# A change to a kernel

A Trainium2 kernel in raw Bass. Each change is traced through the code before it is run; then its result is given, and at the end why.

## The inputs

From the reference program:

~~~python
D_MODEL = 2048
BATCH = 1
SEQ = 256
DEPTH = 1
DEC_BATCH = 8
DEC_SEQ = 1
PAST_LEN = 2048
PAGE_SIZE = 128
EPS = 1e-6
MIX_WIDTH = D_MODEL
GLA_WIDTH = MIX_WIDTH // 2
GDN_WIDTH = MIX_WIDTH - GLA_WIDTH
GLA_HEADS = 4
GLA_DV = GLA_WIDTH // GLA_HEADS
GLA_DK = GLA_DV // 2
GLA_KW = GLA_HEADS * GLA_DK
GLA_GATE_RANK = 16
GLA_GATE_TEMP = 16.0
GDN_HEADS = 8
GDN_DV = GDN_WIDTH // GDN_HEADS
GDN_DK = GDN_DV
GDN_KW = GDN_HEADS * GDN_DK
GDN_VW = GDN_HEADS * GDN_DV
GDN_CONV_DIM = 2 * GDN_KW + GDN_VW
CONV_W = 4
CHUNK = 64
N_MEM = 256
XA_HEADS = 4
XA_HD = D_MODEL // XA_HEADS
D_FF = ((8 * D_MODEL + 767) // 768) * 256
IN_SIZES = (GLA_KW, GLA_KW, GLA_WIDTH, GLA_WIDTH, GLA_GATE_RANK, GDN_CONV_DIM, GDN_VW, GDN_HEADS, GDN_HEADS)
IN_COLS = sum(IN_SIZES)
kernel_name = "hybrid_gla_gdn_memory_decoder"
~~~

The reference program's inputs, by name, type and shape:

~~~text
x_prompt: float32 [1, 256, 2048]
x_sample: float32 [8, 1, 2048]
mem_prompt: float32 [1, 256, 2048]
cache_mem_k: float32 [1, 8, 256, 4, 512]
cache_mem_v: float32 [1, 8, 256, 4, 512]
state_gla: float32 [1, 8, 4, 128, 256]
state_gdn: float32 [1, 8, 8, 128, 128]
state_conv: float32 [1, 8, 3, 3072]
g_mix: float32 [1, 2048]
w_in: float32 [1, 2048, 7200]
gla_w_gate2: float32 [1, 16, 512]
gla_b_gate: float32 [1, 512]
gla_g_out: float32 [1, 256]
gdn_conv_w: float32 [1, 4, 3072]
gdn_a_log: float32 [1, 8]
gdn_dt_bias: float32 [1, 8]
gdn_g_out: float32 [1, 128]
w_out: float32 [1, 2048, 2048]
g_xattn: float32 [1, 2048]
g_mem: float32 [1, 2048]
xa_w_q: float32 [1, 2048, 2048]
xa_w_k: float32 [1, 2048, 2048]
xa_w_v: float32 [1, 2048, 2048]
xa_w_o: float32 [1, 2048, 2048]
g_ffn: float32 [1, 2048]
ffn_w_gate: float32 [1, 2048, 5632]
ffn_w_up: float32 [1, 2048, 5632]
ffn_w_down: float32 [1, 5632, 2048]
g_final: float32 [2048]
~~~

## The kernel

This version passes the check below. Parts that the changes do not touch are left out, as marked.

~~~python
from contextlib import ExitStack
import concourse.bass as bass
from concourse import mybir
F32 = mybir.dt.float32
R32 = mybir.dt.float32r
U32 = mybir.dt.uint32
ACT = mybir.ActivationFunctionType
ALU = mybir.AluOpType
AX_X = mybir.AxisListType.X
ds = bass.ds
P = 128
D = 2048
KT = D // P
T = 256
NB = 8
TT = T + NB
NC = T // P
EPS = 1e-6
GH, GDK, GDV = 4, 128, 256
HB = 8
RANK = 16
CT = 3 * HB
# ... lines 23 to 30 left out
XH, XD = 4, 512
NM = 256
DFF = 5632
HALF_K = DFF // 2 // P
DK_ = HALF_K // 2
GAIN_MIX, GAIN_X, GAIN_MEM, GAIN_FFN, GAIN_FINAL, GAIN_GATE_B, GAIN_GLA, GAIN_GDN = 0, 16, 32, 48, 64, 80, 84, 86
# ... lines 37 to 42 stand in the diff
BOTH = (6, 4)
LAST_U = (6, 7, 4, 5)
UNIT_CREDIT = 2
LO_CREDIT = 4
# ... lines 47 to 53 left out
        self.name, self.slots, self.k, self.s0, self.u0, self.t0 = name, slots, k, s0, u0, t0
        self.down = k == DK_
        self.wide = name in ("mem_k", "mem_v")
        self.loops = slots // 2
        self.narrow = self.down or name == "gu1"
        self.per = 2 if self.down else 4
        self.cols = TT
# ... lines 61 to 72 left out
def build(nc, a, o):
    PH = plan()
    LAST = PH["dn1"]
    with ExitStack() as ctx:
# ... lines 77 to 81 left out
        def place(name, shape, dt, at=None):
            n = 4
            for d in shape[1:]:
                n *= d
            if at is None:
                at = Here.at
                Here.at += (n + 31) // 32 * 32
            return nc.alloc_sbuf_tensor_at(name, shape, dt, offset=at)
        cols = place("cols", [P, 87], F32)
# ... lines 91 to 93 left out
        ones = place("ones", [P, P], F32)
# ... lines 95 to 97 left out
        consts = place("consts", [P, 2], F32)
# ... lines 99 to 108 left out
        raw = place("raw", [P, 2, KT, 256], F32)
        C0 = Here.at
        w_hi = [place(f"w_hi{b}", [P, KT, P], R32) for b in range(2)]
        w_lo = [place(f"w_lo{b}", [P, KT, P], R32) for b in range(2)]
# ... lines 113 to 115 left out
        M0 = Here.at
        cv = place("cv", [P, CT, TT], F32)
        gla = place("gla", [P, 32, TT], F32)
# ... lines 119 to 131 left out
        UNIT = 16 * P * 4
# ... lines 133 to 150 left out
        ges = place("ges", [P, GH, NB], F32, CONVW0)
        gqe = place("gqe", [P, GH * NB, GH * NB], F32, C0)
        grow = place("grow", [GH * NB, GDV], F32, C0 + 4096)
        gkq = place("gkq", [P, GH, NB], F32, G0 + 256)
# ... lines 155 to 161 stand in the diff
        QK = place("QK", [P, 16, P], F32, C0 + 5 * UNIT)
        ktok = place("ktok", [P, 16, P], F32, C0 + 6 * UNIT)
        vb = place("vb", [P, 16, P], F32, C0 + 7 * UNIT)
        rlen = place("rlen", [P, 16, TT], F32, B0 - 8 * TT)
        bst = place("bst", [P, NB, HB, P], F32, RAW0)
        maskc = place("maskc", [P, 4, BW], F32, SQ0)
        diag = place("diag", [P, P], F32, SQ0 + 512)
        Ld = place("Ld", [P, 16, P], F32, C0 + UNIT)
        Yc = place("Yc", [P, 16, BW], F32, B0 + 8192)
        Tc = place("Tc", [P, 16, BW], F32, B0 + 10240)
        EG = place("EG", [P, HB, P], F32, B0)
        kbg = place("kbg", [P, HB, P], F32, B0 + 4096)
        nw = place("nw", [P, HB, P], F32, B0 + 8192)
        bs1 = place("bs1", [P, HB, P], F32, B0 + 12288)
# ... lines 176 to 193 stand in the diff
        q = place("q", [P, KT, TT], F32, Q0)
        kT = place("kT", [P, KT, NM], F32, Q0 + 4 * KT * TT)
        vm = place("vm", [P, 2, D], F32, Q0 + 4 * KT * (TT + NM))
        mrows = place("mrows", [P, 2, D], F32, Q0 + 4 * KT * (TT + NM))
        R1 = Q0 + 4 * KT * (TT + NM) + 8 * D
        pick_row = place("pick_row", [P, NB], R32, R1)
        q_hi = place("q_hi", [P, XH, 4, 2, NB], R32, SSQ0)
# ... lines 201 to 224 left out
        ps = ctx.enter_context(nc.psum_tensor("ps", [P, 8, 512], F32))
        W4 = 4
        raw_landed = [sem(f"raw_landed{b}") for b in range(2)]
        hi_split = sem("hi_split")
        lo_split = sem("lo_split")
        units_done = sem("units_done")
        acc_free = sem("acc_free")
# ... lines 232 to 261 left out
        gla_gated = sem("gla_gated")
        o_gated = sem("o_gated")
        o_hi = sem("o_hi")
# ... lines 265 to 312 left out
        def load(sp, ph, i, j):
            s = ph.s0 + 2 * i + j
            r = (ph.s0 + j) % 2
            sp.wait_ge(lo_split, 2 * s + 1)
# ... lines 317 to 326 left out
            elif ph.down:
                k0 = (HALF_K if ph.name == "dn1" else 0) + j * DK_
# ... lines 329 to 335 left out
            for dst, src in parts:
                sp.dma_start(dst, src).then_inc(raw_landed[r], 16)
        def unit_of(ph, i, u):
            s = ph.s0 + u // 2
            return s % 2, 32 * (s // 2 + i + 1), u % 2, (ph.u0 + u) % 2, ph.u0 + 4 * i + u
        def split_hi(act, ph, i, u):
            r, landed, half, b, n = unit_of(ph, i, u)
            act.wait_ge(raw_landed[r], landed)
            act.wait_ge(units_done, n + 1)
            act.activation(w_part(ph, w_hi[b]), raw_part(ph, r, half), ACT.Copy)\
               .then_inc(hi_split, 1)
        def split_lo(dve, ph, i, u):
            r, landed, half, b, n = unit_of(ph, i, u)
            dve.wait_ge(hi_split, n + 1)
            dve.tensor_tensor(w_part(ph, w_lo[b]), raw_part(ph, r, half), w_part(ph, w_hi[b]), ALU.subtract)\
               .then_inc(lo_split, 1)
        def products(pe, ph, i, u, hi, lo, k0=0):
# ... lines 353 to 356 left out
            if first:
                pe.wait_ge(acc_free, t + (3 if ph.narrow else 1))
            pe.wait_ge(lo_split, n + 1 + LO_CREDIT)
            kk = k0 + (DK_ * (u // 2) if ph.down else 0)
            for k in range(ph.k):
                for m, (w, v) in enumerate(((w_lo, hi), (w_hi, lo), (w_hi, hi))):
                    mm = pe.matmul(ps[:, acc(ph, u), 0:ph.cols], w[b][:, k, :], v[:, kk + k, 0:ph.cols],
# ... lines 364 to 369 stand in the diff
            b, n = (ph.u0 + u) % 2, ph.u0 + 4 * g + u
            t = ph.t0 + 2 * g
            if u == 0:
                pe.wait_ge(acc_free, t + 2)
            pe.wait_ge(lo_split, n + 1 + LO_CREDIT)
            hi, lo = wide(w_hi[b][:, :, :]), wide(w_lo[b][:, :, :])
# ... lines 376 to 381 left out
            mm.then_inc(units_done, 1)
# ... lines 383 to 391 left out
        def acc(ph, u):
            return (ph.t0 + (u % 2 if ph.down else u)) % 4
        def phase_pe(pe, ph, hi, lo):
            with pe.Fori(0, ph.loops) as i:
                for u in range(4):
                    products(pe, ph, i, u, hi, lo)
        N = {}
        for name in ("turned scalars prep gla_pre gla_exp gla_lvl gla_scored gla_picked gla_turned "
# ... lines 400 to 406 stand in the diff
                     "gla_eexp gla_la gla_bgate").split():
            N[name] = sem(name)
        def W(eng, name, n):
            eng.wait_ge(N[name], n)
        def tile_wait(eng, ph, i, u):
            eng.wait_ge(units_done, ph.u0 + 4 * i + u + 1 + UNIT_CREDIT)
        def out_of(ph, u):
            return ps[:, acc(ph, u), 0:ph.cols]
        def dve_take(dve):
            R = rstd[:, :]
            def residual(ph, i, u, base, gain):
                n = i * 2 + (u - 2) if ph.down else i * 4 + u
                tile_wait(dve, ph, i, u)
                dve.tensor_tensor(x[:, ds(n, 1), :], x[:, ds(n, 1), :], out_of(ph, u), ALU.add).then_inc(x_ready, 1)
                dve.wait_ge(x_ready, n + base + KT + 1)
                if gain is not None:
                    g = cols[:, ds(n + gain, 1)]
                    dve.tensor_scalar(act_hi[:, ds(n, 1), :], x[:, ds(n, 1), :], g, None, ALU.mult).then_inc(x_split, 1)
                    dve.wait_ge(x_split, n + base + 1)
                    dve.scalar_tensor_tensor(out=act_lo[:, ds(n, 1), :], in0=x[:, ds(n, 1), :], scalar=g,
                                             in1=act_hi[:, ds(n, 1), :], op0=ALU.mult, op1=ALU.subtract)\
                       .then_inc(acc_free, 1)
            def scaled(dst, r):
                def f(ph, i, u):
                    tile_wait(dve, ph, i, u)
                    dve.tensor_tensor(dst[:, ds(i * 4 + u, 1), 0:ph.cols], out_of(ph, u), r, ALU.mult)\
                       .then_inc(acc_free, 1)
                return f
            def gdn(ph, i, u):
# ... lines 436 to 439 left out
                dve.tensor_tensor(pre[:, b, 3:3 + TT], out_of(ph, u), R, ALU.mult).then_inc(acc_free, 1)
                dve.wait_ge(acc_free, ph.t0 + n + 1 + ACC_CREDIT)
# ... lines 442 to 453 left out
            def gate_up(half):
                def f(ph, i, u):
# ... lines 456 to 459 left out
                    if u % 2 == 0:
                        dve.tensor_tensor(g_s[:, b, :], out_of(ph, u), R, ALU.mult).then_inc(acc_free, 1)
                        return
                    dve.tensor_tensor(u_s[:, b, :], out_of(ph, u), R, ALU.mult).then_inc(acc_free, 1)
                    dve.wait_ge(gate_act, c + 1)
                    dve.wait_ge(acc_free, ph.t0 + 4 * i + u + 1 + ACC_CREDIT)
# ... lines 466 to 472 left out
            def down(last):
                def f(ph, i, u):
# ... lines 475 to 479 left out
                    ins.then_inc(acc_free, 1)
# ... lines 481 to 488 left out
        def heads_of(bank):
            return ps[:, bank, :].rearrange("p (u t) -> p u t", u=4)
# ... lines 491 to 494 left out
        def _(sp):
# ... lines 496 to 519 left out
            sp.wait_ge(units_done, PH["w_out"].u0 + UNIT_CREDIT)
# ... lines 521 to 527 left out
            sp.dma_start(new_rows[0:NB, :], gvrow[:, :]).then_inc(new_rows_kept, 16)
            sp.wait_ge(lo_split, PH["w_out"].u0 + LO_CREDIT)
            sp.dma_start(bst[:, :, :, :], a["state_gdn"][0].rearrange("b h k v -> k b h v")).then_inc(N["bst_landed"], 16)
            W(sp, "gla_out", 3)
            sp.dma_start(o["gla_p"][0, 0].rearrange("h k v -> k h v"), gsf[:, :, :]).then_inc(N["state_out"], 16)
# ... lines 533 to 539 stand in the diff
            def rest(name, first):
                ph = PH[name]
                if first:
                    with sp.Fori(1, ph.loops) as i:
# ... lines 544 to 555 left out
            def piece_in(p):
# ... lines 557 to 559 left out
                elif p < EARLY_PIECES + RING:
                    sp.wait_ge(units_done, PH["mem_k"].u0 + UNIT_CREDIT)
# ... lines 562 to 565 left out
                dst, landed, _ = piece_at(p)
# ... lines 567 to 571 left out
                sp.dma_start(dst[:, :, :], part.rearrange("(m p) d -> p m d", p=P)).then_inc(landed, 16)
# ... lines 573 to 609 left out
        def _(pool):
# ... lines 611 to 654 left out
            def taken(ph):
                return lambda n: pool.wait_ge(acc_free, n + ph.t0 + 1 + ACC_CREDIT)
            squares(1, lambda n: pool.wait_ge(x_ready, n + 1), x, TT)
            pool.wait_ge(acc_free, PH["w_out"].t0 + ACC_CREDIT)
# ... lines 659 to 669 left out
            for m in range(2):
                for s in range(2):
                    ins = pool.tensor_copy(sqk[:, m:NB:2, 16 * m + s:16 * m + s + 34 * HB - 33:34],
                                           cv[:, 8 * s:8 * s + 8, T + m:TT:2].rearrange("p h b -> p b h"))
# ... lines 674 to 679 stand in the diff
                                   diag[:, :].unsqueeze(1).broadcast_to([P, 4, P]), ALU.mult).then_inc(N["gdn_bt"], 1)
            W(pool, "y_done", 4 * (SQUARE_LEVELS - 1) + 1)
            for g in range(4):
                v = QK[:, 4 * g:4 * g + 4, :]
                pool.tensor_tensor(v, v, tri[:, :].unsqueeze(1).broadcast_to([P, 4, P]), ALU.mult)\
                    .then_inc(N["gdn_qkm"], 1)
            squares(2, taken(PH["w_out"]), x, TT)
# ... lines 687 to 698 left out
        def _(pe):
            def turn(dst, src):
                return pe.transpose(dst, src, ident[0:src.shape[0], 0:src.shape[0]])
            def sum_squares(k, width):
                pe.wait_ge(ssq_ready, KT * k)
                pe.matmul(ps[:, 7, 0:width], ones[:, :], ssq[:, 0:width], start=True, stop=True).then_inc(sum_ready, 1)
# ... lines 705 to 734 left out
            pe.wait_ge(acc_free, PH["w_out"].t0 + ACC_CREDIT)
# ... lines 736 to 824 left out
            def pairs(g):
                b0 = 4 * (g % 2)
# ... lines 827 to 842 left out
            pe.wait_ge(N["bst_landed"], 16)
# ... lines 844 to 861 left out
            def sample_rows():
# ... lines 863 to 869 left out
                pe.matmul(ps[:, 1, 2 * 64:3 * 64], ones[:, :], skq[:, :, :].rearrange("p b h -> p (b h)"),
                          start=True, stop=True).then_inc(N["gdn_sbc"], 1)
# ... lines 872 to 901 left out
            def both(g):
# ... lines 903 to 905 left out
                b0 = BOTH[g % 2]
# ... lines 907 to 941 left out
            W(pe, "gdn_kbg", 3)
            W(pe, "gdn_qkm", 5)
            for g in range(2):
                for n in range(4):
# ... lines 946 to 987 stand in the diff
                if h:
                    W(pe, "s_dot", (10, 18, 26)[h - 1] - 6 + 1 + 2)
                for d in range(4):
                    mm = turn(ps[0:2 * NB, 6, d * P:(d + 1) * P], q_both[:, h, d, :, :].rearrange("p m b -> p (m b)"))
                mm.then_inc(q_turned, 1)
            def spread_query(n):
                W(pe, "s_dot", n + 1)
                if n in (0, 6, 14, 22):
                    pe.wait_ge(q_kept, (0, 6, 14, 22).index(n) + 1)
# ... lines 997 to 1118 left out
        MX, SUM, REC, MSUM, MRSTD = range(5)
        SCALE = XD ** -0.5
        @block.scalar
        def _(act):
            def split(ph, i, u):
                split_hi(act, ph, i, u)
            def rms(k, width, n):
                act.wait_ge(sum_ready, k)
                act_link(act, act.activation(rstd[:, 0:width], ps[:, 7, 0:width], ACT.Ln, scale=1.0 / n,
                                             bias=consts[:, 0:1]))
                act.activation(rstd[:, 0:width], rstd[:, 0:width], ACT.Exp, scale=-0.5).then_inc(rstd_ready, 1)
            def none(ph, i, u):
# ... lines 1131 to 1143 left out
            def output_gate(t0):
                def f(ph, i, u):
                    act.wait_ge(acc_free, ph.t0 + 4 * i + u + 1 + ACC_CREDIT)
                    v = gla[:, ds(i * 4 + (16 + t0 + u), 1), :]
                    act.activation(v, v, ACT.Silu).then_inc(N["silu_g"], 1)
                return f
            def gate_take(ph, i, u):
                if u % 2 == 0:
                    act.wait_ge(acc_free, ph.t0 + 4 * i + u + 1 + ACC_CREDIT)
# ... lines 1153 to 1201 left out
            def run(name, take, nxt, before=None):
                ph = PH[name]
                with act.Fori(0, ph.loops - 1) as i:
                    for u in range(4):
                        if before is not None:
                            before(i, u)
                        split(ph, i, u + 2) if u < 2 else split(ph, i + 1, u - 2)
                        take(ph, i, u)
                i = ph.loops - 1
                for u in range(4):
                    if before is not None:
                        before(i, u)
                    if u < 2:
                        split(ph, i, u + 2)
                    elif nxt is not None:
                        split(PH[nxt], 0, u - 2)
                    take(ph, i, u)
# ... lines 1219 to 1228 left out
            act.activation(rlen[:, :, :], rlen[:, :, :], ACT.Exp, scale=-0.5).then_inc(N["gdn_ln"], 1)
# ... lines 1230 to 1238 left out
            for g, rows in enumerate((3 * CT, 4 * CT, 4 * CT)):
                act.activation(tails[0:rows, g, :], ps[0:rows, 1, g * P:(g + 1) * P], ACT.Copy).then_inc(N["tails_copied"], 1)
            W(act, "gla_dec", 1)
            act_link(act, act.activation(gaz[:, :, :], gaz[:, :, :], ACT.Exp, scale=-1.0))
            act.activation(sm(SP_), sm(SP_), ACT.Ln, bias=c1).then_inc(N["scalars"], 1)
            act.activation(gaz[:, :, :], gaz[:, :, :], ACT.Ln, bias=c1).then_inc(N["gla_exp"], 1)
            W(act, "gdn_scal", 1)
            act.activation(sm(EG1), sm(GC), ACT.Exp)
            act.activation(sm(KD), sm(GD), ACT.Exp)
            act.activation(sm(EGL), sm(GL), ACT.Exp).then_inc(N["gdn_scal"], 1)
# ... lines 1249 to 1254 stand in the diff
                    W(act, "gla_turned", 1)
                    W(act, "gla_bgate", 1)
                    for c in range(NC):
                        for m in range(2):
                            act.activation(gvt[:, c, m * 512:(m + 1) * 512], ps[:, 4 + 2 * c + m, :], ACT.Copy)\
# ... lines 1260 to 1265 left out
            for m in range(2):
                act.activation(gkdt[:, 4 * m:4 * m + 4, :], heads_of(m), ACT.Copy).then_inc(N["gla_tok"], 1)
            for m in range(2):
                act.activation(gvrow[:, m * 512:(m + 1) * 512], ps[0:NB, 2 + m, :], ACT.Copy).then_inc(N["gla_tok"], 1)
# ... lines 1270 to 1275 left out
            for g in range(4):
                W(act, "gdn_turned", g + 1)
                act.activation(ktok[:, 4 * g:4 * g + 4, :], heads_of(2 * (g % 2)), ACT.Copy).then_inc(N["gdn_ktok"], 1)
            W(act, "gla_smm", NB)
            act.activation(grow[:, :], ps[0:GH * NB, 5, 0:GDV], ACT.Copy).then_inc(rows_copied, 1)
# ... lines 1281 to 1286 left out
            def sum_taken(t):
                W(act, "norm_sum", t + 1)
                act.activation(nsq[:, 2 * t + 1, :], ps[:, 5, 0:TT], ACT.Copy).then_inc(N["norm_rb"], 1)
            decay_exps(0)
            act.wait_ge(gla_done, 1)
            act.activation(nsq, gla[:, 0:8, :], ACT.Square).then_inc(N["norm_sq"], 1)
# ... lines 1293 to 1301 left out
            act.activation(rstd_gla, rstd_gla, ACT.Ln, bias=consts[:, 0:1], scale=1.0 / GDV).then_inc(N["norm_rb"], 1)
            W(act, "norm_rb", GH + 1)
            act.activation(rstd_gla, rstd_gla, ACT.Exp, scale=-0.5).then_inc(N["norm_rb"], 1)
            act.wait_ge(srow_done, 1)
            act.activation(srow[:, :], ps[0:32, 1, :], ACT.Copy).then_inc(rows_copied, 1)
            for n in range(4 * (LEVELS - 2)):
                l, g = 2 + n // 4, n % 4
                W(act, "y_done", n + 1)
                if l <= SQUARE_LEVELS:
                    act.activation(Yc[:, 4 * g:4 * g + 4, :],
                                   ps[:, Y_BANK[n % 3], 0:4 * BW].rearrange("p (u t) -> p u t", u=4), ACT.Copy)\
                       .then_inc(N["y_copied"], 1)
                else:
                    act.activation(Y[:, 4 * g:4 * g + 4, :], heads_of(WHOLE_Y[g]), ACT.Copy).then_inc(N["y_copied"], 1)
                if n == 3:
                    W(act, "gdn_sbc", 1)
# ... lines 1318 to 1360 stand in the diff
                    act_link(act, act.activation(q[:, 8:16, 0:T], mrows[:, c, :].rearrange("p (k t) -> p k t", k=8),
                                                 ACT.Square, accum_out=small[:, MSUM, c:c + 1]))
                act_link(act, act.activation(small[:, MRSTD, 0:2], small[:, MSUM, 0:2], ACT.Ln, scale=1.0 / D,
                                             bias=consts[:, 0:1]))
                act_link(act, act.activation(small[:, MRSTD, 0:2], small[:, MRSTD, 0:2], ACT.Exp, scale=-0.5))
            def keep_rows(g, v):
# ... lines 1367 to 1369 left out
                act.wait_ge(units_done, ph.u0 + 4 * g + 4 + UNIT_CREDIT)
                for c in range(2):
                    act.activation(vm[:, c, g * XD:(g + 1) * XD], ps[:, (ph.t0 + 2 * g + c) % 4, :], ACT.Copy,
                                   scale=small[:, MRSTD, c:c + 1]).then_inc(acc_free, 1)
            def keep_columns(g):
# ... lines 1375 to 1377 left out
                for m in range(2):
                    act.activation(flat(kT[:, 4 * g + 2 * m:4 * g + 2 * m + 2, :]), ps[:, 4 + m, :], ACT.Copy).then_inc(k_kept, 1)
            def exponentials(h):
                W(act, "att_max", h + 1)
                for c in range(NC):
                    ins = act.activation(pr[:, h, c * NM:(c + 1) * NM], ps[:, 4, c * NM:(c + 1) * NM], ACT.Exp, scale=SCALE,
                                         bias=small[:, MX, 2 * h + c:2 * h + c + 1],
                                         accum_out=small[:, SUM, 2 * h + c:2 * h + c + 1])
                ins.then_inc(N["att_exp"], 1)
            def first_values(n):
                dst, landed, count = piece_at(NB * XH + n)
                act.wait_ge(landed, count)
                act.activation(dst[:, 0, :], dst[:, 0, :], ACT.Copy, scale=pT_s[:, 0, n:n + 1]).then_inc(v_first, 1)
            for n in range(3 * KT):
# ... lines 1392 to 1396 left out
                if n in (4, 10, 18, 26):
# ... lines 1398 to 1401 left out
                    act.activation(q_rows[0:2 * NB, h % 2, :], ps[0:2 * NB, 6, :], ACT.Copy).then_inc(q_kept, 1)
# ... lines 1403 to 1408 left out
                if n in (23, 27, 31, 35):
                    h = (n - 23) // 4
                    W(act, "att_pturned", h + 1)
                    act.activation(prT[:, h, 0:2 * T], ps[:, 5, :], ACT.Copy).then_inc(N["att_pT"], 1)
# ... lines 1413 to 1424 left out
            act.activation(orow[:, :], ps[0:NB * XH, 6, :], ACT.Copy).then_inc(rows_copied, 1)
# ... lines 1426 to 1438 left out
        def _(dve):
            scaled, gdn, residual, gate_up, down = dve_take(dve)
            def link(ins):
                dve_link(dve, ins)
            def split(ph, i, u):
                split_lo(dve, ph, i, u)
            def run(name, take, nxt):
                ph = PH[name]
                with dve.Fori(0, ph.loops - 1) as i:
                    for u in range(4):
                        take(ph, i, u)
                        split(ph, i, u + 2) if u < 2 else split(ph, i + 1, u - 2)
                i = ph.loops - 1
                for u in range(4):
                    take(ph, i, u)
                    if u < 2:
                        split(ph, i, u + 2)
                    elif nxt is not None:
                        split(PH[nxt], 0, u - 2)
            def halves_of(k, src, gain, hi, lo, done):
# ... lines 1459 to 1461 left out
                dve.scalar_tensor_tensor(out=lo[:, k, 0:w], in0=src, scalar=g, in1=hi[:, k, 0:w], op0=ALU.mult,
                                         op1=ALU.subtract).then_inc(done, 1)
# ... lines 1464 to 1619 left out
            for g in range(4):
                W(dve, "gdn_turned", g + 1)
                dve.tensor_copy(vb[:, 4 * g:4 * g + 4, :], heads_of(2 * (g % 2) + 1)).then_inc(N["gdn_vb"], 1)
# ... lines 1623 to 1630 left out
            def masks(g):
                W(dve, "gdn_dexp", g + 1)
                b0 = 4 * (g % 2)
# ... lines 1634 to 1654 left out
            def scale_keys(part):
                kt4 = four(ktok[:, :, :])
                if part == 0:
                    W(dve, "gdn_ktok", 4)
                    dve.tensor_tensor(kbg[:, :, :], kt4[:, :, 1, :], sm(EG1)[:, :, 1:2].broadcast_to([P, HB, P]), ALU.mult)\
                       .then_inc(N["gdn_kbg"], 1)
                if part == 1:
                    dve.tensor_tensor(cv[:, 0:HB, P:T], cv[:, 0:HB, P:T], EG[:, :, :], ALU.mult)
                if part >= 2:
                    if part == 2:
                        W(dve, "gdn_kbg", 1)
                    h0 = 4 * (part - 2)
                    dve.tensor_tensor(kt4[:, h0:h0 + 4], kt4[:, h0:h0 + 4],
                                      sm(KDB)[:, h0:h0 + 4, 0:2].unsqueeze(3).broadcast_to([P, 4, 2, P]), ALU.mult)\
                       .then_inc(N["gdn_kbg"], 1)
# ... lines 1670 to 1691 left out
            def sample_sums():
                for m, k in ((0, EG1), (1, BETA)):
                    dve.tensor_tensor(sdiag[:, m, :, :], i8, sm(k)[0:NB, :, 2].unsqueeze(1).broadcast_to([NB, NB, HB]), ALU.mult)
                dve.tensor_tensor(skq[:, :, :], on_samples(cv[:, 0:8, T:TT]), on_samples(cv[:, 8:16, T:TT]), ALU.mult)\
                   .then_inc(N["gdn_sx"], 1)
            def sample_outputs():
# ... lines 1698 to 1700 left out
                dve.tensor_copy(gdk0[:, 1, :].rearrange("p (b h) -> p b h", h=HB), on_samples(cv[:, 8:16, T:TT]))
                prod = sbc[:, 192:320].rearrange("p (n s) -> p s n", s=2)
                rows = [v[:, :, :].rearrange("p b h -> p (b h)") for v in (su, so, skq2)]
                link(dve.tensor_tensor(rows[0], prod[:, 1, :], decay, ALU.mult))
                link(dve.tensor_tensor(su[:, :, :], on_samples(cv[:, 16:24, T:TT]), su[:, :, :], ALU.subtract))
                link(dve.tensor_tensor(rows[0], rows[0], beta, ALU.mult))
                link(dve.tensor_tensor(rows[1], prod[:, 0, :], decay, ALU.mult))
# ... lines 1708 to 1720 stand in the diff
            for n in range(4 * (LEVELS - 2)):
                l, g = 2 + n // 4, n % 4
                W(dve, "tyuy_done", n + 1)
                tm, um = Tm[:, 4 * g:4 * g + 4, :], U[:, 4 * g:4 * g + 4, :]
                mask = b3(levels[:, l, :], 4).bitcast(U32)
                if l <= SQUARE_LEVELS:
                    link(dve.copy_predicated(Tc[:, 4 * g:4 * g + 4, :],
                                             maskc[:, l - 2, :].unsqueeze(1).broadcast_to([P, 4, BW]).bitcast(U32),
                                             ps[:, T_BANK[n % 3], 0:4 * BW].rearrange("p (u t) -> p u t", u=4)))
                    for b in range(P // BW):
                        at = slice(BW * b, BW * b + BW)
                        ins = dve.transpose(U[at, 4 * g:4 * g + 4, at], Tc[at, 4 * g:4 * g + 4, :])
                    if l == SQUARE_LEVELS:
                        link(ins)
                        ins = dve.transpose(units(Tm, g), units(U, g))
                    ins.then_inc(N["inv_ready"], 1)
                elif l == SQUARE_LEVELS + 1:
# ... lines 1738 to 1778 stand in the diff
                W(dve, "m_turned", n + 1 + 2)
                src = ps[:, W4 + u % 2, 0:NM]
                g = cols[:, ds(n + GAIN_MEM, 1)]
                dve.tensor_scalar(ow_hi[:, ds(n, 1), 0:NM], src, g, None, ALU.mult).then_inc(N["m_ready"], 1)
                W(dve, "m_ready", n + 1)
                dve.scalar_tensor_tensor(out=ow_lo[:, ds(n, 1), 0:NM], in0=src, scalar=g, in1=ow_hi[:, ds(n, 1), 0:NM],
                                         op0=ALU.mult, op1=ALU.subtract).then_inc(m_taken, 1)
# ... lines 1786 to 1789 left out
            def halve_query(h):
                dve.wait_ge(acc_free, PH["x_q"].t0 + 4 * h + 4 + ACC_CREDIT)
                of_samples = q[:, 4 * h:4 * h + 4, T:TT]
                link(dve.tensor_copy(q_hi[:, h, :, 0, :], of_samples))
                dve.tensor_tensor(q_both[:, h, :, 1, :], of_samples, q_hi[:, h, :, 0, :], ALU.subtract).then_inc(q_halved, 1)
            def sample_scores(n):
                h, b = n // NB, n % NB
                src, landed, count = piece_at(n)
                W(dve, "s_qb", n + 1)
                dve.wait_ge(landed, count)
# ... lines 1800 to 1850 left out
            for j in range(KT):
# ... lines 1852 to 1856 left out
                dve.tensor_tensor(ow_lo[:, j, 0:T], src, ow_hi[:, j, 0:T], ALU.subtract).then_inc(N["att_oe"], 1)
# ... lines 1858 to 1862 left out
            dve.tensor_tensor(by_head(ow_lo[:, :, T:TT]), src, by_head(ow_hi[:, :, T:TT]), ALU.subtract).then_inc(N["s_oe"], 1)
# ... lines 1864 to 1923 left out
    arrays, ins, outs = {}, {}, {}
# ... lines 1925 to 1927 left out
        ins[name] = nc.dram_tensor(f"in_{name}_dram", v.shape, _mybir.dt.from_np(v.dtype), kind="ExternalInput").ap()
# ... lines 1929 to 1933 left out
~~~

## The check

Each version is built for the chip and then run in the instruction-level simulator with its race detector on. The run must end, and the outputs must be finite and agree with the reference within bounds. A version can fail by a data race, a semaphore race, a deadlock, NaN or inf, wrong values, a read of memory that it has not written, or a refusal by the build. The simulator fills memory that was never written with NaN and refuses most reads of bytes that still belong to an earlier tile. The race detector takes semaphore waits and drains, with what follows from them, as order. Queue order serves between TensorE's matmuls and transposes, except in the row-tile case below; on another engine it does not order a compute instruction's write after an earlier compute instruction's read, whatever the distance. It also counts as data races, when nothing orders them, two engines on one PSUM bank and 32-partition quadrant, reads included; two matmuls from different row tiles of one tiling mode into one bank and quadrant; and two Pool instructions in which different Q7 cores both read or both write the same 16 partitions, the cores being counted from each operand's start partition. A wait on an engine's compute instruction covers its earlier compute instructions. Most reads of SBUF or PSUM bytes last written under another tensor's name are refused, padding included.

## Change 1, to the kernel above

~~~diff
--- before.py
+++ after.py
@@ -37,6 +37,7 @@
 LEVELS = 8
 SQUARE_LEVELS = 5
 BW = 32
+HALF_ORDER = (0, 2, 1, 3)
 Y_BANK = (0, 2, 3)
 T_BANK = (5, 4, 6)
 WHOLE_Y = (1, 2, 3, 0)
@@ -155,7 +156,7 @@
         gks = place("gks", [P, GH, NB], F32, CONVW0 + 128)
         gel = place("gel", [P, GH, 1], F32, G0 + 512)
         got = place("got", [P, 8, NB], F32, G0 + 544)
-        U = place("U", [P, 16, P], F32, C0)
+        U = place("U", [P, 16, P], F32, C0 + 3 * UNIT)
         Tm = place("Tm", [P, 16, P], F32, C0 + UNIT)
         Y = place("Y", [P, 16, P], F32, C0 + 2 * UNIT)
         Lt = place("Lt", [P, 16, P], F32, C0 + 4 * UNIT)
@@ -176,18 +177,23 @@
         uu = place("uu", [P, 16, P], F32, S0)
         bsf = place("bsf", [P, HB, P], F32, B0)
         urow = place("urow", [HB * NB, P], F32, B0 + 4096)
-        sbc = place("sbc", [P, 320], F32, C0 + 3 * UNIT)
+        sbc = place("sbc", [P, 320], F32, C0 + 5120)
         sdiag = place("sdiag", [NB, 2, NB, HB], F32, C0 + 8 * UNIT)
         skq = place("skq", [P, NB, HB], F32, C0 + 8 * UNIT + 512)
         su = place("su", [P, NB, HB], F32, C0 + 8 * UNIT)
         gdk0 = place("gdk0", [P, 2, NB * HB], F32, C0 + 8 * UNIT + 256)
         gdk = place("gdk", [P, 2, NB * HB], F32, M0 + 83456 + 64)
-        so = place("so", [P, NB, HB], F32, C0 + 3 * UNIT + 2048)
-        skq2 = place("skq2", [P, NB, HB], F32, C0 + 3 * UNIT + 2560)
+        so = place("so", [P, NB, HB], F32, C0 + 7168)
+        skq2 = place("skq2", [P, NB, HB], F32, C0 + 7680)
         srow = place("srow", [32, 4 * P], F32, B0 + 6144)
         sqk = cv[:, 16:24, 0:T]
         nsq = gla[:, 8:16, :]
         osq = cv[:, 8:16, :]
+        TILE = 4 * TT
+        oa_hi = place("oa_hi", [P, KT // 2, TT], R32, M0 + 32 * TILE)
+        oa_lo = place("oa_lo", [P, KT // 2, TT], R32, M0 + 24 * TILE)
+        ob_hi = place("ob_hi", [P, KT // 2, TT], R32, M0 + 8 * TILE)
+        ob_lo = place("ob_lo", [P, KT // 2, TT], R32, M0 + 16 * TILE)
         ow_hi = place("ow_hi", [P, KT, TT], R32, M0)
         ow_lo = place("ow_lo", [P, KT, TT], R32, M0 + 4 * KT * TT)
         Q0 = M0 + 8 * KT * TT
@@ -364,6 +370,51 @@
                                    start=first and k == 0 and m == 0,
                                    stop=last and k == ph.k - 1 and m == 2)
             mm.then_inc(units_done, 1)
+        def half_split_hi(act, u, h):
+            ph = PH["w_out"]
+            r, landed, half, b, n = unit_of(ph, 0, u)
+            k0 = 8 * (u // 2)
+            act.wait_ge(raw_landed[r], landed)
+            if h:
+                W(act, "half_done", HALF_ORDER.index(u) + 1)
+            act.activation(w_hi[b][:, k0:k0 + 8, :], raw[:, r, 8 * h:8 * h + 8, half * P:half * P + P], ACT.Copy)\
+               .then_inc(hi_split if h else N["half_hi"], 1)
+        def half_split_lo(dve, u, h):
+            ph = PH["w_out"]
+            r, landed, half, b, n = unit_of(ph, 0, u)
+            k0 = 8 * (u // 2)
+            if h:
+                dve.wait_ge(hi_split, n + 1)
+            else:
+                W(dve, "half_hi", HALF_ORDER.index(u) + 1)
+            dve.tensor_tensor(w_lo[b][:, k0:k0 + 8, :], raw[:, r, 8 * h:8 * h + 8, half * P:half * P + P],
+                              w_hi[b][:, k0:k0 + 8, :], ALU.subtract).then_inc(lo_split if h else N["half_lo"], 1)
+        def half_products(pe, u, h, k_from=0, k_to=8):
+            ph = PH["w_out"]
+            b, n, k0 = (ph.u0 + u) % 2, ph.u0 + u, 8 * (u // 2)
+            hi, lo = (ob_hi, ob_lo) if h else (oa_hi, oa_lo)
+            if k_from == 0:
+                if h:
+                    pe.wait_ge(lo_split, n + 1 + LO_CREDIT)
+                else:
+                    W(pe, "half_lo", HALF_ORDER.index(u) + 1)
+            for k in range(k_from, k_to):
+                for m, (w, v) in enumerate(((w_lo, hi), (w_hi, lo), (w_hi, hi))):
+                    mm = pe.matmul(ps[:, acc(ph, u), 0:TT], w[b][:, k0 + k, :], v[:, k, :],
+                                   start=h == 0 and k == 0 and m == 0, stop=h == 1 and k == 7 and m == 2)
+            if k_to == 8:
+                mm.then_inc(units_done if h else N["half_done"], 1)
+        def out_products(pe, i, u):
+            ph = PH["w_out"]
+            b, n = (ph.u0 + u) % 2, ph.u0 + 4 * i + u
+            pe.wait_ge(acc_free, ph.t0 + 4 * i + u + 1)
+            pe.wait_ge(lo_split, n + 1 + LO_CREDIT)
+            for k in range(KT):
+                hi, lo = (ob_hi, ob_lo) if k >= 8 else (oa_hi, oa_lo)
+                for m, (w, v) in enumerate(((w_lo, hi), (w_hi, lo), (w_hi, hi))):
+                    mm = pe.matmul(ps[:, acc(ph, u), 0:TT], w[b][:, k, :], v[:, k % 8, :],
+                                   start=k == 0 and m == 0, stop=k == KT - 1 and m == 2)
+            mm.then_inc(units_done, 1)
         def rows_wait(eng, v, g):
             eng.wait_ge(acc_free, PH["mem_v" if v else "mem_k"].t0 + 2 * g + 2 + ACC_CREDIT)
         def wide_products(pe, ph, g, u):
@@ -400,7 +451,7 @@
                      "gla_tok gla_mm gla_out gla_s gla_smm sstate_landed state_out gla_dec gla_qe "
                      "gdn_sq gdn_sum gdn_ln gdn_normed gdn_turned gdn_ktok gdn_vb gdn_g gdn_gcol gdn_scal "
                      "gdn_pair gdn_dmin gdn_dexp gdn_lt gdn_qkm gdn_bt y_done y_copied tyuy_done inv_ready "
-                     "gdn_kbg gdn_f1 gdn_e1 gdn_f2 gdn_e2 gdn_f3 gdn_e3 gdn_f4 gdn_e4 bst_landed gdn_sx gdn_sbc gdn_sval "
+                     "gdn_kbg gdn_f gdn_e gdn_out half_hi half_lo half_done o_mixed bst_landed gdn_sx gdn_sbc gdn_sval "
                      "gdn_ub gdn_u norm_sq norm_sum norm_rb silu_g o_ready tails_copied "
                      "m_turned m_ready att_qk att_max att_exp att_norm att_pturned att_pT att_o att_oe "
                      "k_out s_qb s_dot s_st s_sm s_exp s_pn s_ptt s_pT s_o s_oe y_norm y_turned y_copied_act y_copied_dve "
@@ -533,7 +584,7 @@
             sp.wait_ge(srow_done, 1)
             for j in range(2):
                 load(sp, PH["w_out"], 0, j)
-            W(sp, "gdn_e4", 4)
+            W(sp, "gdn_out", 4)
             sp.dma_start(o["gdn_p"][0, 0].rearrange("h k v -> k h v"), bsf[:, :, :]).then_inc(N["state_out"], 16)
             W(sp, "gdn_ub", 1)
             sp.dma_start(new_rows[NB:2 * NB, :].rearrange("b (h d) -> (b h) d", d=P), urow[:, :]).then_inc(new_rows_kept, 16)
@@ -674,6 +725,10 @@
             ins.then_inc(columns_ready, 1)
             W(pool, "norm_sq", 1)
             pool.tensor_tensor(nsq[:, 0:8:2, :], nsq[:, 0:8:2, :], nsq[:, 1:8:2, :], ALU.add).then_inc(N["gdn_qkm"], 1)
+            W(pool, "silu_g", 19)
+            for m in range(2):
+                v = gla[:, 16 + 4 * m:20 + 4 * m, :]
+                pool.tensor_tensor(v, v, gla[:, 4 * m:4 * m + 4, :], ALU.mult).then_inc(N["o_mixed"], 1)
             for g in range(4):
                 W(pool, "gdn_lt", g + 1)
                 pool.tensor_tensor(Ld[:, 4 * g:4 * g + 4, :], Lt[:, 4 * g:4 * g + 4, :],
@@ -946,42 +1001,57 @@
                     h = 4 * g + n
                     pe.matmul(unit_ps(g, n), kbg[:, h, :], U[:, 2 * h + 1, :], start=True, stop=True)
                     mm = pe.matmul(unit_ps(2 + g, n), U[:, 2 * h, :], vb[:, 2 * h, :], start=True, stop=True)
-                mm.then_inc(N["gdn_f1"], 1)
+                mm.then_inc(N["gdn_f"], 1)
             for g in range(2):
-                W(pe, "gdn_e1", g + 1)
+                W(pe, "gdn_e", g + 1)
                 for n in range(4):
                     h = 4 * g + n
                     pe.matmul(unit_ps(4 + g, n), ktok[:, 2 * h, :], uu[:, 2 * h, :], start=True, stop=True)
                     mm = pe.matmul(unit_ps(6 + g, n), uu[:, 2 * h, :], QK[:, 2 * h, :], start=True, stop=True)
-                mm.then_inc(N["gdn_f2"], 1)
+                mm.then_inc(N["gdn_f"], 1)
             for g in range(2):
-                W(pe, "gdn_e2", g + 1)
+                W(pe, "gdn_e", g + 3)
                 for n in range(4):
                     h = 4 * g + n
                     pe.matmul(unit_ps(g, n), U[:, 2 * h + 1, :], vb[:, 2 * h + 1, :], start=True, stop=False)
                     mm = pe.matmul(unit_ps(g, n), nw[:, h, :], bs1[:, h, :], start=False, stop=True)
-                mm.then_inc(N["gdn_f3"], 1)
+                mm.then_inc(N["gdn_f"], 1)
             W(pe, "gdn_sval", 1)
             turn(ps[0:NB * HB, 2, 0:P], su[:, :, :].rearrange("p b h -> p (b h)")).then_inc(N["gdn_u"], 1)
             for g in range(2):
-                W(pe, "gdn_e3", g + 1)
+                W(pe, "gdn_e", g + 5)
                 for n in range(4):
                     h = 4 * g + n
                     pe.matmul(unit_ps(4 + g, n), bs1[:, h, :], cv[:, h, P:T], start=True, stop=False)
                     pe.matmul(unit_ps(4 + g, n), uu[:, 2 * h + 1, :], QK[:, 2 * h + 1, :], start=False, stop=True)
                     mm = pe.matmul(unit_ps(6 + g, n), ktok[:, 2 * h + 1, :], uu[:, 2 * h + 1, :], start=True, stop=True)
-                mm.then_inc(N["gdn_f4"], 1)
-            for g in range(2):
+                mm.then_inc(N["gdn_f"], 1)
+            def head_sums(g):
+                ph = PH["w_out"]
                 W(pe, "norm_sq", g + 2)
-                b0 = 4 * g
+                banks = (acc(ph, 2), acc(ph, 3)) if g == 0 else (4, 5)
                 for t in range(4):
-                    pe.matmul(ps[:, b0 + t // 2, (t % 2) * T:(t % 2 + 1) * T], ones[:, :], osq[:, 4 * g + t, 0:T],
-                              start=True, stop=True)
-                mm = pe.matmul(ps[:, 2 + g, 0:32], ones[:, :], osq[:, 4 * g:4 * g + 4, T:TT],
-                               start=True, stop=True)
+                    mm = pe.matmul(ps[:, banks[t // 2], (t % 2) * T:(t % 2 + 1) * T], ones[:, :], osq[:, 4 * g + t, 0:T],
+                                   start=True, stop=True)
+                if g == 1:
+                    mm = pe.matmul(ps[:, 6, 0:64], ones[:, :], osq[:, :, T:TT], start=True, stop=True)
                 mm.then_inc(N["norm_sum"], 1)
+            W(pe, "o_ready", 2)
+            W(pe, "gdn_ub", 1)
+            head_sums(0)
+            half_products(pe, 0, 0, 0, 4)
+            head_sums(1)
+            half_products(pe, 0, 0, 4, 8)
+            W(pe, "norm_rb", GH + 2 + 1)
+            half_products(pe, 2, 0)
+            half_products(pe, 1, 0)
+            half_products(pe, 3, 0)
             W(pe, "o_ready", 4)
-            phase_pe(pe, PH["w_out"], ow_hi, ow_lo)
+            for u in range(4):
+                half_products(pe, u, 1)
+            with pe.Fori(1, PH["w_out"].loops) as i:
+                for u in range(4):
+                    out_products(pe, i, u)
             pe.wait_ge(acc_free, PH["x_q"].t0 + ACC_CREDIT)
             def turn_query(h):
                 pe.wait_ge(q_halved, h + 1 + 1)
@@ -1249,6 +1319,13 @@
             W(act, "gla_la", 1)
             act.activation(ges[:, :, :], gz[:, :, T:TT], ACT.Exp).then_inc(N["gla_bgate"], 1)
             for l in range(1, LEVELS):
+                if l == 4:
+                    W(act, "silu_g", 16)
+                    for e in range(2):
+                        v = gla[:, 16 + e:24:2, :]
+                        act.activation(v, v, ACT.Copy, scale=cols[:, GAIN_GLA + e:GAIN_GLA + e + 1]).then_inc(N["silu_g"], 1)
+                    v = gla[:, 24:32, :]
+                    act.activation(v, v, ACT.Copy, scale=cols[:, GAIN_GDN:GAIN_GDN + 1]).then_inc(N["silu_g"], 1)
                 W(act, "gla_dec", l + 1)
                 act.activation(gE[l % 2][:, :, :], gE[l % 2][:, :, :], ACT.Exp).then_inc(N["gla_exp"], 1)
                 if l == 2:
@@ -1318,43 +1395,62 @@
                     act.activation(sbc[:, :], ps[:, 1, 0:320], ACT.Copy).then_inc(sx_copied, 1)
             W(act, "norm_rb", GH + 2)
             act.wait_ge(N["state_out"], 16)
+            def gated_hi(m):
+                act.wait_ge(gla_gated, 2 * m + 2)
+                act.activation(oa_hi[:, 4 * m:4 * m + 4, :], gla[:, 16 + 4 * m:20 + 4 * m, :], ACT.Copy).then_inc(o_hi, 1)
             for g in range(2):
-                W(act, "gdn_f1", g + 1)
+                W(act, "gdn_f", g + 1)
                 act.activation(nw[:, 4 * g:4 * g + 4, :], heads_of(g), ACT.Copy, scale=-1.0)
-                act.activation(uu[:, 8 * g:8 * g + 8:2, :], heads_of(2 + g), ACT.Copy).then_inc(N["gdn_e1"], 1)
+                act.activation(uu[:, 8 * g:8 * g + 8:2, :], heads_of(2 + g), ACT.Copy).then_inc(N["gdn_e"], 1)
+            gated_hi(0)
             for g in range(2):
-                W(act, "gdn_f2", g + 1)
+                W(act, "gdn_f", g + 3)
                 act.activation(bs1[:, 4 * g:4 * g + 4, :], heads_of(4 + g), ACT.Copy)
-                act.activation(cv[:, 4 * g:4 * g + 4, 0:P], heads_of(6 + g), ACT.Copy).then_inc(N["gdn_e2"], 1)
+                act.activation(cv[:, 4 * g:4 * g + 4, 0:P], heads_of(6 + g), ACT.Copy).then_inc(N["gdn_e"], 1)
+            gated_hi(1)
+            W(act, "gdn_sval", 1)
+            half_split_hi(act, 0, 0)
+            half_split_hi(act, 2, 0)
             for g in range(2):
-                W(act, "gdn_f3", g + 1)
-                act.activation(uu[:, 8 * g + 1:8 * g + 8:2, :], heads_of(g), ACT.Copy).then_inc(N["gdn_e3"], 1)
+                W(act, "gdn_f", g + 5)
+                act.activation(uu[:, 8 * g + 1:8 * g + 8:2, :], heads_of(g), ACT.Copy).then_inc(N["gdn_e"], 1)
             W(act, "gdn_u", 1)
             act.activation(urow[:, :], ps[0:NB * HB, 2, 0:P], ACT.Copy).then_inc(N["gdn_ub"], 1)
-            split(PH["w_out"], 0, 0)
-            W(act, "gdn_sval", 1)
+            half_split_hi(act, 1, 0)
+            half_split_hi(act, 3, 0)
             for g in range(2):
-                W(act, "gdn_e4", 2 * g + 1)
+                W(act, "gdn_out", 2 * g + 1)
                 act.activation(osq[:, 4 * g:4 * g + 4, :], cv[:, 4 * g:4 * g + 4, :], ACT.Square).then_inc(N["norm_sq"], 1)
-            split(PH["w_out"], 0, 1)
             for g in range(2):
                 W(act, "norm_sum", GH + g + 1)
+                banks = (acc(PH["w_out"], 2), acc(PH["w_out"], 3)) if g == 0 else (4, 5)
                 for t in range(2):
-                    act.activation(osq[:, 4 * g + 2 * t:4 * g + 2 * t + 2, 0:T],
-                                   ps[:, 4 * g + t, :].rearrange("p (h t) -> p h t", h=2), ACT.Ln,
-                                   bias=consts[:, 0:1], scale=1.0 / P)
-                act.activation(osq[:, 4 * g:4 * g + 4, T:TT], ps[:, 2 + g, 0:32].rearrange("p (h b) -> p h b", h=4),
-                               ACT.Ln, bias=consts[:, 0:1], scale=1.0 / P).then_inc(N["norm_rb"], 1)
+                    ins = act.activation(osq[:, 4 * g + 2 * t:4 * g + 2 * t + 2, 0:T],
+                                         ps[:, banks[t], :].rearrange("p (h t) -> p h t", h=2), ACT.Ln,
+                                         bias=consts[:, 0:1], scale=1.0 / P)
+                if g == 1:
+                    ins = act.activation(osq[:, :, T:TT], ps[:, 6, 0:64].rearrange("p (h b) -> p h b", h=8),
+                                         ACT.Ln, bias=consts[:, 0:1], scale=1.0 / P)
+                ins.then_inc(N["norm_rb"], 1)
             W(act, "norm_rb", GH + 2 + 2)
             for g in range(2):
                 act.activation(osq[:, 4 * g:4 * g + 4, :], osq[:, 4 * g:4 * g + 4, :], ACT.Exp, scale=-0.5)\
                    .then_inc(N["norm_rb"], 1)
-            act.wait_ge(gla_gated, 4)
+            half_split_hi(act, 0, 1)
             for g in range(2):
                 act.wait_ge(o_gated, g + 1)
-                for c in (g, 2 + g):
-                    act.activation(ow_hi[:, 4 * c:4 * c + 4, :], gla[:, 16 + 4 * c:20 + 4 * c, :], ACT.Copy).then_inc(o_hi, 1)
-            run("w_out", none, "x_q")
+                act.activation(ob_hi[:, 4 * g:4 * g + 4, :], gla[:, 24 + 4 * g:28 + 4 * g, :], ACT.Copy).then_inc(o_hi, 1)
+            for u in range(1, 4):
+                half_split_hi(act, u, 1)
+            ph = PH["w_out"]
+            split(ph, 1, 0)
+            split(ph, 1, 1)
+            with act.Fori(1, ph.loops - 1) as i:
+                for u in range(4):
+                    split(ph, i, u + 2) if u < 2 else split(ph, i + 1, u - 2)
+            i = ph.loops - 1
+            for u in range(4):
+                split(ph, i, u + 2) if u < 2 else split(PH["x_q"], 0, u - 2)
             def memory_rstd():
                 act.wait_ge(mrows_landed, 16)
                 for c in range(NC):
@@ -1708,13 +1804,12 @@
                 link(dve.tensor_tensor(rows[2], rows[0], dots, ALU.mult))
                 dve.tensor_tensor(on_samples(cv[:, 0:8, T:TT]), so[:, :, :], skq2[:, :, :], ALU.add).then_inc(N["gdn_sval"], 1)
             def gla_gate(p):
-                for j in (2 * p, 2 * p + 1):
-                    ins = dve.scalar_tensor_tensor(out=gla[:, j, :], in0=gla[:, j, :],
-                                                   scalar=cols[:, GAIN_GLA + j % 2:GAIN_GLA + j % 2 + 1], in1=nsq[:, 2 * p + 1, :],
-                                                   op0=ALU.mult, op1=ALU.mult)
-                link(ins)
+                if p == 0:
+                    W(dve, "norm_rb", GH + 2)
+                    W(dve, "o_mixed", 2)
                 v = gla[:, 16 + 2 * p:18 + 2 * p, :]
-                dve.tensor_tensor(v, v, gla[:, 2 * p:2 * p + 2, :], ALU.mult).then_inc(gla_gated, 1)
+                dve.tensor_tensor(v, v, nsq[:, 2 * p + 1:2 * p + 2, :].broadcast_to([P, 2, TT]), ALU.mult)\
+                   .then_inc(gla_gated, 1)
             def units(v, g):
                 return v[:, 4 * g:4 * g + 4, :].rearrange("p n t -> p (n t)")
             sample_sums()
@@ -1738,41 +1833,60 @@
                     b0 = BOTH[g % 2]
                     dve.copy_predicated(tm, b3(levels[:, 0, :], 4).bitcast(U32), heads_of(b0))
                     dve.copy_predicated(um, mask, heads_of(b0 + 1)).then_inc(N["inv_ready"], 1)
-                    if g >= 2:
-                        scale_keys(g - 2)
+                    scale_keys(g - 2) if g >= 2 else gla_gate(g)
                 else:
                     dve.copy_predicated(um, mask, heads_of(LAST_U[g])).then_inc(N["inv_ready"], 1)
-                    if g < 2:
-                        scale_keys(g + 2)
+                    scale_keys(g + 2) if g < 2 else gla_gate(g)
             sample_outputs()
-            W(dve, "norm_rb", GH + 2)
-            W(dve, "silu_g", 16)
-            for p in range(GH):
-                gla_gate(p)
+            for m in range(2):
+                dve.wait_ge(o_hi, m + 1)
+                dve.tensor_tensor(oa_lo[:, 4 * m:4 * m + 4, :], gla[:, 16 + 4 * m:20 + 4 * m, :],
+                                  oa_hi[:, 4 * m:4 * m + 4, :], ALU.subtract).then_inc(N["o_ready"], 1)
+            half_split_lo(dve, 0, 0)
+            half_split_lo(dve, 2, 0)
+            W(dve, "gdn_f", 6)
+            half_split_lo(dve, 1, 0)
             for g in range(2):
-                W(dve, "gdn_f4", g + 1)
-                dve.tensor_copy(cv[:, 4 * g:4 * g + 4, P:T], heads_of(4 + g)).then_inc(N["gdn_e4"], 1)
+                W(dve, "gdn_f", g + 7)
+                dve.tensor_copy(cv[:, 4 * g:4 * g + 4, P:T], heads_of(4 + g)).then_inc(N["gdn_out"], 1)
                 link(dve.tensor_tensor(bsf[:, 4 * g:4 * g + 4, :], bs1[:, 4 * g:4 * g + 4, :],
                                        sm(EGL)[:, 4 * g:4 * g + 4, 1:2].broadcast_to([P, 4, P]), ALU.mult))
                 dve.tensor_tensor(bsf[:, 4 * g:4 * g + 4, :], bsf[:, 4 * g:4 * g + 4, :], heads_of(6 + g), ALU.add)\
-                   .then_inc(N["gdn_e4"], 1)
+                   .then_inc(N["gdn_out"], 1)
+            half_split_lo(dve, 3, 0)
+            W(dve, "gdn_out", 3)
+            for g in range(2):
+                v = gla[:, 24 + 4 * g:28 + 4 * g, :]
+                dve.tensor_tensor(v, v, cv[:, 4 * g:4 * g + 4, :], ALU.mult).then_inc(N["o_mixed"], 1)
             dve.tensor_copy(gdk[:, :, :], gdk0[:, :, :])
-            split(PH["w_out"], 0, 0)
             for g in range(2):
                 W(dve, "norm_rb", GH + 2 + 2 + g + 1)
-                for j in range(4 * g, 4 * g + 4):
-                    ins = dve.scalar_tensor_tensor(out=cv[:, j, :], in0=cv[:, j, :], scalar=cols[:, GAIN_GDN:GAIN_GDN + 1],
-                                                   in1=osq[:, j, :], op0=ALU.mult, op1=ALU.mult)
-                link(ins)
+                W(dve, "o_mixed", 2 + g + 1)
                 v = gla[:, 24 + 4 * g:28 + 4 * g, :]
-                dve.tensor_tensor(v, v, cv[:, 4 * g:4 * g + 4, :], ALU.mult).then_inc(o_gated, 1)
-            for n, c in enumerate((0, 2, 1, 3)):
-                dve.wait_ge(o_hi, n + 1)
-                dve.tensor_tensor(ow_lo[:, 4 * c:4 * c + 4, :], gla[:, 16 + 4 * c:20 + 4 * c, :], ow_hi[:, 4 * c:4 * c + 4, :],
-                                  ALU.subtract).then_inc(N["o_ready"], 1)
-            split(PH["w_out"], 0, 1)
+                dve.tensor_tensor(v, v, osq[:, 4 * g:4 * g + 4, :], ALU.mult).then_inc(o_gated, 1)
+            half_split_lo(dve, 0, 1)
+            for g in range(2):
+                dve.wait_ge(o_hi, 2 + g + 1)
+                dve.tensor_tensor(ob_lo[:, 4 * g:4 * g + 4, :], gla[:, 24 + 4 * g:28 + 4 * g, :],
+                                  ob_hi[:, 4 * g:4 * g + 4, :], ALU.subtract).then_inc(N["o_ready"], 1)
+            for u in range(1, 4):
+                half_split_lo(dve, u, 1)
             dve.wait_ge(x_ready, KT)
-            run("w_out", lambda ph, i, u: residual(ph, i, u, 0, GAIN_X), "x_q")
+            ph = PH["w_out"]
+            def out_taken(i, u):
+                residual(ph, i, u, 0, GAIN_X)
+            for u in range(4):
+                out_taken(0, u)
+                if u >= 2:
+                    split(ph, 1, u - 2)
+            with dve.Fori(1, ph.loops - 1) as i:
+                for u in range(4):
+                    out_taken(i, u)
+                    split(ph, i, u + 2) if u < 2 else split(ph, i + 1, u - 2)
+            i = ph.loops - 1
+            for u in range(4):
+                out_taken(i, u)
+                split(ph, i, u + 2) if u < 2 else split(PH["x_q"], 0, u - 2)
             queries = scaled(q, rstd[:, :])
             def query_and_memory(ph, i, u):
                 n = i * 4 + u
~~~

### Trace

1. Diff in order.
- `HALF_ORDER` is new.
- `U` moves from C0 to C0+3*UNIT. `sbc`, `so`, `skq2` move to C0+5120, +7168, +7680.
- `oa_hi`, `oa_lo`, `ob_hi`, `ob_lo` are laid over gla 8..15, gla 0..7, cv 8..15, cv 16..23.
- New helpers: `half_split_hi`, `half_split_lo`, `half_products`, `out_products`.
- Semaphores are renamed to `gdn_f`, `gdn_e`, `gdn_out`; `half_hi`, `half_lo`, `half_done`, `o_mixed` are added.
- SP waits `gdn_out` 4. Pool mixes gla 16..23.
- PE: new counts, `head_sums`, half products on w_out. ACT: gain copies at l == 4, `gated_hi`, half splits, own w_out loop. DVE: `gla_gate` moves into the inversion, half splits, own w_out loop.

2. Overlays. TT=264, so TILE=1056; cv is tiles 0..23, gla 24..55. `oa_hi` is gla 8..15, which is `nsq`. `gated_hi(m)` waits `gla_gated` 2m+2; heads 2m and 2m+1 read nsq 4m+1 and 4m+3, and the write covers nsq 4m..4m+3. That is ordered. `oa_lo` covers gla 0..7, last read by Pool for `o_mixed`; `gla_gate(0)` waits `o_mixed` 2. `ob_hi` group g lies on `osq` group g, read by DVE before `o_gated` g+1. `ob_lo` lies on cv 16..23, whose last readers (`sample_outputs` and the PE sample matmuls) come before the `norm_sum` increments of `head_sums`. All four are written before PE reads them.

3. Arithmetic. The gate tile 16+j takes gain j%2 through `16 + e:24:2`, the same gain gla j had; 24..31 take `GAIN_GDN`. Products commute up to rounding. `silu_g` is 16 plus 3 copies = 19, which Pool waits. A Copy with a [P,1] scale is a form already used in `keep_rows`. `o_mixed`: Pool makes 1 and 2, DVE 3 and 4 only after its own wait for 2, so no increments mix.

4. PSUM. `head_sums(0)` uses two accumulator banks of 0..3. Those were last read by ACT before `gdn_e` 6 and `gdn_ub` 1, both waited. `head_sums(1)` uses 4, 5, 6 after `norm_sq` 3, which follows `gdn_out` 3; DVE read bank 4 at 1, bank 6 at 2, bank 5 at 3. `half_products` for u=2 and u=3 wait `norm_rb` GH+3, after the Ln reads of the first sums. Splitting unit 0 around `head_sums(1)` clears no accumulation bits, as the banks differ: the Trainium skill's PSUM page limits a `first_mm` clear to its own 2 KiB bank. The four open groups sit in four banks.

5. Half buffers. Units u and u+2 share b, one in k 0..7 and one in k 8..15. PE order 0,2,1,3 gives `half_done` 1,2,3,4, matching `HALF_ORDER.index(u) + 1`. `split(ph, 1, 0)` waits `units_done` u0+5, so unit 2 is finished (credit 2), and unit 0 before it.

6. Does `half_split_lo` meet a live `U`? `U` is now `w_lo[1]`. PE reads it in the first and third stages, the last counted by `gdn_f` 6. DVE waits that before unit 1 but not before units 0 and 2. So it is safe only if b = (u0+u)%2 is 0 for u=0, an even u0. `plan()` is left out. With an odd u0, DVE writes U units 0..7 after only `gdn_f` 4 while PE reads U[:, 1] for `gdn_f` 5: a race. The swap of `U` and `sbc`, and the `gdn_sval` wait before unit 0's hi half, fit an even u0.

7. The raw loads need a relation between s0 and u0. Let u0 = 2*s0 - c. `load` for slot s waits `lo_split >= 2*s + 1`. It overwrites the raw half of slot s-2, whose second unit is 2s-3-c and brings lo_split to 2s-2-c+4 = 2s+2-c. The passing kernel must cover that read, so c >= 1. An even u0 then makes c at least 2.

8. Take c = 2 at w_out. Before w_out lo_split is u0+4, as SP's `wait_ge(lo_split, PH["w_out"].u0 + LO_CREDIT)` shows. `load(sp, PH["w_out"], 0, 0)` waits 2*s0+1 = u0+3: passes. `load(..., 0, 1)` waits 2*s0+3 = u0+5, which is w_out unit 0's increment. In the earlier code DVE's `split(PH["w_out"], 0, 0)` gave it, needing only slot 0.

9. Follow the new order. Unit 0's h=0 half increments `half_lo`, not `lo_split`. `lo_split` moves only in `half_split_lo(dve, 0, 1)`. Before that ACT runs `half_split_hi(act, 2, 0)`, where unit 2 has r = (s0+1)%2 and waits `raw_landed[r]` for slot 1. Slot 1's DMA is behind SP's wait for u0+5. ACT therefore stops before the `gdn_f` 5 copies, DVE stops in `half_split_lo(dve, 2, 0)` on `half_hi` 2, and PE stops at the last `gdn_e` waits. Nothing can raise `lo_split`: a closed cycle SP, ACT, DVE, SP.

10. With c = 1 slot 1's wait is u0+4 and passes, so the cycle is absent; but then u0 is odd and step 6 gives the U race. c = 0 escapes both but contradicts step 7, unless an unseen line in `load` adds order.

11. The remaining loop. `with pe.Fori(1, loops)` waits `acc_free` t0+4i+u+1, matching bank reuse; DVE takes units 0..3, then splits (1,0) and (1,1) after takes 2 and 3, then loops from i=1. ACT's stream pairs with it. Count totals for `o_hi` (4), `o_gated` (2) and `norm_rb` are unchanged.

12. Ranking. Each relation consistent with the printed waits leads to a failure: a hang at the second w_out load (even u0), or a race on `U` (odd u0). The buffer moves and the placement of the `gdn_f` 6 wait fit the even case, so a deadlock is the forecast, with the race as the runner-up and the unseen `plan()` as the reason for doubt.

Verdict before the run: it deadlocks (chance of passing: 27 in 100).

### Result

The version failed with a data race.

~~~text
RaceCondition: Single-core race (core 0)
WRITE(w_lo1_67) without proper synchronization with prior op READ(U_109) which is PE instruction #3400, but this WRITE is only synchronized with PE instructions through #3399.
Prior Instruction I-2949 :  PE Matmult wait:S[gdn_e]>=3 out=[dt.float32@ps_set:[[4096, 128], [1, 128]]] in=[dt.float32@vb_115_set+128:[[2048, 128], [1, 128]], dt.float32@U_109_set+128:[[2048, 128], [1, 128]]] start_tensor_calc=True stop_tensor_calc=False tile_size=(128, 128) tile_position=(0, 0) 
Current Instruction I-9428 : DVE TensorTensor wait:S[half_hi]>=1 out=[dt.float32r@w_lo1_67_set:[[2048, 128], [1, 1024]]] in=[dt.float32@raw_63_set+4096:[[8192, 128], [256, 8], [1, 128]], dt.float32r@w_hi1_65_set:[[2048, 128], [1, 1024]]] op=AluOpType.subtract  update:S[half_lo]++1
~~~

## Trying a fix

Step 6's odd-`u0` race: the DVE write to `w_lo1` in `half_split_lo(dve, 0, 0)` waits only `half_hi` 1 and meets PE's stage-three read of `U` unit 1 (`gdn_e` 3). Each half needs its own count: `gdn_f` 5 for unit 0, 6 for unit 2.

~~~diff
--- before.py
+++ after.py
@@ -1843,7 +1843,8 @@
                 dve.tensor_tensor(oa_lo[:, 4 * m:4 * m + 4, :], gla[:, 16 + 4 * m:20 + 4 * m, :],
                                   oa_hi[:, 4 * m:4 * m + 4, :], ALU.subtract).then_inc(N["o_ready"], 1)
+            W(dve, "gdn_f", 5)
             half_split_lo(dve, 0, 0)
+            W(dve, "gdn_f", 6)
             half_split_lo(dve, 2, 0)
-            W(dve, "gdn_f", 6)
             half_split_lo(dve, 1, 0)
             for g in range(2):
~~~

`gdn_f` 5 covers PE's reads of `U` units 0 to 7, `gdn_f` 6 those of 8 to 15. PE reaches both on ACT's `gdn_e` 3 and 4, which need nothing later from DVE, so no cycle arises. Unit 1 still comes after 6. With c = 1 the second load passes. The doubt is a later hazard, unseen so far, from left-out placements or loads. Chance of passing: 72 in 100.

The patched version passed the check.

The run confirms that waiting `gdn_f` 5 and then 6 closes the race, and no cycle or second fault appears; the patched version was not run on a chip. The patch cures the fault and keeps every buffer move. It gives up the overlap of DVE's low half for unit 0 with the first group of PE's third stage, and that of unit 2's low half with the whole stage; unit 0's may still overlap the second group. No other printed place needs mending.

## Why change 1 failed

A weight half that shares bytes with scratch may be written only after a wait or an explicit drain that covers the scratch's last reader. Here `W(dve, "gdn_f", 6)` stood only before unit 1.

Before the change `w_lo[1]` held `sbc`, `so` and `skq2`, last read by DVE itself before `gdn_sval`. `U` lay on `w_hi[0]`, which ACT first split for unit 1, after its wait for `gdn_e4` 3, and so after PE's third stage.

A chip is exposed too: the Trainium skill's overview says engines run in parallel and order only through semaphores.

The trace in hindsight. Step 6 found the exact race but kept it conditional. Step 7's "An even u0 then makes c at least 2" is a true implication; the false step is "Take c = 2 at w_out" in step 8, which adopts its premise. The even parity came from the end of step 6, inferred from how neatly the new layout suited it, which is the very property under test.

Step 7's arithmetic pointed the other way. Unit 2s-3-c brings `lo_split` to 2s+2-c, and `load` waits `2 * s + 1`; these are equal exactly at c = 1. Then u0 = 2*s0 - 1 is odd. With c = 2 the wait would ask for one unit more than the buffer needs. That is strong evidence, though not a proof.

Steps 8 and 9 built the hang on c = 2. With c = 1, slot 1 waits 2*s0+3 = u0+4, already reached, so the cycle does not exist; the patched version keeps those waits and ends. Step 12 then ranked the hang above the race because the moves "fit the even case", the same borrowed assumption. Step 10 had already stated the true outcome.

To carry over. When a scratch tensor is moved onto one half of an alternating weight buffer, derive which half the first unit writes from the unit numbering, or from the existing wait counts where the numbering is not at hand, not from how well the new layout fits, and check that the wait for the scratch's last reader stands before that write.
